# A change to a kernel

A Trainium2 kernel in raw Bass. Each change is traced through the code before it is run; then its result is given, and at the end why.

## The inputs

From the reference program:

~~~python
D_MODEL = 1024
BATCH = 1
SEQ = 256
DEPTH = 2
GRID_W = 64
CTX_LEN = 256
N_MIXERS = 2
D_FF = 4 * D_MODEL
N_MOD = 6
NORM_EPS = 1e-6
MLA_HEADS = 8
MLA_NOPE = 128
MLA_ROPE = 64
MLA_V = 128
MLA_Q_RANK = 384
MLA_KV_RANK = 256
ROPE_BASE = 10000.0
Q_BLOCK = 128
GLA_HEADS = 4
GLA_DK = D_MODEL // 2 // GLA_HEADS
GLA_DV = D_MODEL // GLA_HEADS
GLA_GATE_RANK = 16
GLA_TAU = 16.0
GLA_CHUNK = 64
D_FF_2 = 4 * D_MODEL
CONV_W = 3
ML_HEADS = 8
ML_DV = D_MODEL // ML_HEADS
ML_DQK = ML_DV // 2
ML_QK_COLS = 2 * ML_HEADS * ML_DQK
ML_QKV_COLS = ML_QK_COLS + ML_HEADS * ML_DV
ML_PROJ_COLS = ML_QKV_COLS + ML_HEADS * ML_DV
ML_CHUNK = 128
EPS = 1e-6
N_CONV_LAYERS = (DEPTH + N_MIXERS - 1) // N_MIXERS
N_MLSTM_LAYERS = DEPTH // N_MIXERS
_drawn_inputs = setup_inputs
def setup_inputs(seed=0):
    out = dict(first_inputs(seed))
    for name, value in second_inputs(seed + 1).items():
        if name != "x":
            out[name + "_2"] = value
    return out
def setup_inputs(seed=0):
    import zlib
    import numpy as np
    out = dict(_drawn_inputs(seed))
    spreads = {}
    factors = {'mla_g_q': 8.0,
     'mla_g_kv': 3.829,
     'gla_g_o': 46.477,
     'ml_norm_w_2': 50.682,
     'gla_b_gate': 3.088}
    for name, (base, spread) in spreads.items():
        noise = np.random.default_rng([zlib.crc32(name.encode()), seed]).standard_normal(out[name].shape)
        drawn = base * np.exp(spread * noise) if base else spread * noise
        out[name] = jnp.asarray(drawn.astype(out[name].dtype))
    for name, factor in factors.items():
        out[name] = (out[name] * factor).astype(out[name].dtype)
    return out
~~~

## The kernel

This version passes the check below. Parts that the changes do not touch are left out, as marked.

~~~python
import math
from contextlib import ExitStack
import numpy as np
import concourse.bass as bass
from concourse import mybir
F32 = mybir.dt.float32
F32R = mybir.dt.float32r
BF16 = mybir.dt.bfloat16
I32 = mybir.dt.int32
ALU = mybir.AluOpType
ACT = mybir.ActivationFunctionType
AX = mybir.AxisListType
D = 1024
# ... lines 14 to 22 left out
    at = [0]
    def add(name, a):
        full = np.zeros((128, a.shape[1]), np.float32)
# ... lines 26 to 56 left out
    half = 32
# ... lines 58 to 67 left out
class Table:
# ... lines 69 to 71 left out
    def put(self, key, mark):
        if self.counting:
            assert key not in self.value, key
            self.value[key] = mark
        assert self.value[key] == mark, key
    def __call__(self, *key):
        if self.counting and key not in self.value:
# ... lines 79 to 82 left out
        self.sem, self.at, self.n = sem, at, 0
    def up(self, *key, by=1):
        self.n += by
        if key:
            self.at.put(key, (self.sem, self.n))
        return self.sem, by
# ... lines 89 to 93 left out
    def wait_ge(self, sem, value):
        if value > self.seen.get(id(sem), 0):
            self.seen[id(sem)] = value
            self.e.wait_ge(sem, value)
class BankUse:
    def __init__(self, banks, key, b, n):
        self.banks, self.key, self.b, self.n = banks, key, b, n
# ... lines 101 to 105 left out
    def filled(self, part=0):
        return self.banks.full[self.b].up("full", part, *self.key)
    def full(self, part=0):
        return self.banks.at("full", part, *self.key)
# ... lines 110 to 115 left out
        self.aps, self.full, self.empty, self.at = aps, full, empty, at
# ... lines 117 to 121 left out
    def take(self, *key):
        b = self.queue.pop(0)
        n = self.uses[b]
        self.uses[b] += 1
        if self.at.counting:
            assert key not in self.place, key
            self.place[key] = (b, n)
        assert self.place[key] == (b, n)
        return BankUse(self, key, b, n)
# ... lines 131 to 133 left out
    def of(self, *key):
        b, n = self.place.get(key, (0, 0)) if self.at.counting else self.place[key]
        return BankUse(self, key, b, n)
class Ring:
    def __init__(self, bufs, at):
        self.bufs, self.at = bufs, at
# ... lines 140 to 144 left out
    def take(self, *key):
        i = self.n % len(self.bufs)
        self.n += 1
        self.place[key] = i
        self.order.append(key)
        return self.bufs[i]
# ... lines 151 to 156 left out
    def of(self, *key):
        return self.bufs[self.place.get(key, 0) if self.at.counting else self.place[key]]
# ... lines 159 to 161 left out
    def then_inc(self, sem, by=1):
        return self
    def wait_ge(self, sem, value):
        return self
    def dma_start(self, *a, **k):
        return self
# ... lines 168 to 171 left out
    def activation(self, *a, **k):
        return self
    def tensor_tensor(self, *a, **k):
        return self
    def tensor_scalar(self, *a, **k):
        return self
# ... lines 178 to 195 left out
def ada_units():
    units = []
    for li, part in ADA_ORDER:
        types = (1,) if (li in (1, 3) and part > 1) else (0, 1)
        if part == 0:
            units.append(((li, 0), ("none",), ("rows", li)))
        for ch in range(2):
            for kk in range(4):
                end = None
                if kk == 3:
                    end = ("finish", li, part, ch, types, ch == 1)
                elif part == 0 and ch == 0 and kk == 1:
                    end = ("columns", li)
# ... lines 209 to 211 left out
CHUNK = {(0, 1, 1): 0}
# ... lines 213 to 215 left out
class Walk:
    def __init__(self, n_blocks, split, unit, close):
        self.n_blocks, self.split, self.unit, self.close = n_blocks, split, unit, close
        self.at = self.cut = 0
        self.units = list(UNITS)
        self.open, self.done, self.closing = set(), set(), []
        self.lag, self.rate, self.credit = 3, 0.0, 0.0
        self.quiet = ()
        self.low_by_pool = False
    def step(self):
        key, unit, end = self.units.pop(0)
        self.unit(unit)
# ... lines 228 to 234 stand in the diff
            _, key, end = self.closing.pop(0)
            self.close(end)
            if end[0] == "finish" and end[5]:
# ... lines 238 to 245 left out
        if self.at in self.quiet:
# ... lines 247 to 259 left out
        for key in keys:
# ... lines 261 to 267 left out
    def cut_next(self, pool=False):
        if self.cut < self.n_blocks:
            self.split(self.cut, pool)
            self.cut += 1
    def take(self):
        n = self.at
        while self.cut < min(n + NSPL, self.n_blocks):
            self.cut_next(self.low_by_pool)
        self.at += 1
        self.pump()
        return n
# ... lines 279 to 301 left out
        for kk in range(0, D, 256):
# ... lines 303 to 335 left out
class Kern:
    def __init__(self, nc, A, out, ctx):
        self.A, self.out = A, out
        self.at = at = Table()
        self.ctx, self.nc = ctx, nc
        self.signals = []
        def sig(name):
            self.signals.append(Signal(ctx.enter_context(nc.semaphore(name)), at))
            return self.signals[-1]
        def sem(name):
            return ctx.enter_context(nc.semaphore(name))
# ... lines 347 to 353 stand in the diff
        self.pool_zero = sig("pool_zero")
        self.ada_early = [sig(f"ada_early{i}") for i in range(NADA)]
        self.ada_in = [sig(f"ada_in{i}") for i in range(NADA)]
        self.rows_in = sig("rows_in")
        self.mla_in, self.gla_in, self.gla_in2 = sig("mla_consts_in"), sig("gla_consts_in"), sig("gla_gate_in")
        self.conv_in, self.ml_in, self.ml_in2 = sig("conv_taps_in"), sig("mlstm_consts_in"), sig("mlstm_norm_in")
        self.out_done = sig("out_done")
# ... lines 361 to 366 stand in the diff
        self.y_gated, self.x_dve = sig("y_gated"), sig("x_dve")
        self.u_hi, self.u_sq, self.u_lo = sig("u_hi"), sig("u_sq"), sig("u_lo")
        self.act_own, self.dve_own, self.pool_own = sig("act_own"), sig("dve_own"), sig("pool_own")
        self.cq_scaled, self.cq_hi, self.o_hi, self.roped = sig("cq_scaled"), sig("cq_hi"), sig("o_hi"), sig("roped")
        self.score_max, self.p_exp, self.p_scaled = sig("score_max"), sig("p_exp"), sig("p_scaled")
        self.log_act, self.gate, self.decay, self.k_end = sig("log_act"), sig("gate"), sig("decay"), sig("k_end")
        self.qk_scaled, self.state, self.att = sig("qk_scaled"), sig("state"), sig("att")
# ... lines 374 to 378 left out
        self.zeroed, self.sigmoid = sig("zeroed"), sig("sigmoid")
        self.lay_out()
    def lay_out(self):
        nc, ctx, at = self.nc, self.ctx, self.at
        def sb(name, shape, dt=F32, stack=ctx):
            return stack.enter_context(nc.sbuf_tensor(name, shape, dt))
        self.X = sb("X", [128, 4, D])
# ... lines 386 to 400 stand in the diff
        self.minus_half = sb("minus_half", [128, 16])
        self.silu_t = self.Y[:, 3840:3936]
        self.bgc = sb("bgc", [128, 2, 80])
        self.mod = sb("mod", [128, 2, 4, 2, 8])
# ... lines 405 to 425 left out
        for li in range(4):
# ... lines 427 to 495 left out
        self.at.counting = False
    def cap(self, name):
        a, n = CONST_SLICES[name]
        return self.A["consts"][:, a:a + n]
# ... lines 500 to 521 left out
def pe_program(pe, k):
    w, ps, at = Waits(pe), k.banks, k.at
    HHL = (k.HH, k.HL)
# ... lines 525 to 534 left out
    def mm(o, st, mv, start=True, stop=True):
        return pe.matmul(o, st, mv, start=start, stop=stop, skip_group_check=True)
    def block_ready(n):
        w.wait_ge(*at("w hi", n))
        w.wait_ge(*at("w lo", n))
# ... lines 540 to 546 left out
    def close(c):
        if c[0] == "columns":
# ... lines 549 to 552 left out
            w.wait_ge(*at("ident"))
            pe.transpose(b[:, 0:48], k.gb[0:48, 0, 0:128], k.ident[0:48, 0:48])
            pe.transpose(b[:, 48:80], k.gb[0:32, 1, 0:128], k.ident[0:32, 0:32]).then_inc(*b.filled())
            ps.give(b)
        elif c[0] == "finish":
            li, part, ch, types = c[1:5]
            n = CHUNK[li, part, ch]
            w.wait_ge(*at("ada sum", n, 3))
            w.wait_ge(*at("ones"))
            if part in (2, 5):
# ... lines 563 to 579 stand in the diff
        for t in (hf * 2, hf * 2 + 1):
            for kp, b in zip(kps, bs):
                w.wait_ge(*b.before())
                w.wait_ge(*at("row", li, which, t, kp // 2))
                for j in range(2):
                    kk, c = kp * 2 + j, j * 256 + (t % 2) * 128
                    p = pe.transpose(b[:, c:c + 128], k.Y4[:, t, kk * 128:kk * 128 + 128], k.ident[:])
                if t % 2:
                    p.then_inc(*b.filled())
        return bs
    def hidden_ready(li, which):
        made = (0, 1) if which == 0 or LAYERS[li]["both"] else (1,)
        def ready(kt):
            for hf in made:
                w.wait_ge(*at("hidden", li, which, hf, kt // 2))
        return ready
    def proj_feat(key, nblocks, c0, c1, ready, first=0, late=None):
        for nb in range(first, first + nblocks):
            bs = [ps.take(*key, nb * 2), ps.take(*key, nb * 2 + 1)]
            for kk in range(2):
# ... lines 600 to 611 left out
                if kk == 0:
                    p.then_inc(*k.w_used.up("w used", n))
# ... lines 614 to 616 left out
    def proj_feat_halves(key, li, which, rest):
        slots = walk.take4(False)
        bs = [ps.take(*key, n) for n in range(4)]
        for hf in range(2):
            c = hf * 256
            for nb in range(2):
                for kk in range(2):
# ... lines 624 to 627 left out
                    for m in range(2):
                        b = bs[nb * 2 + m]
                        w.wait_ge(*b.before())
                        for q in range(4):
                            kt = kk * 4 + q
                            w.wait_ge(*at("hidden hi", li, which, hf, kt // 2))
# ... lines 634 to 640 left out
                    elif hf == 1:
                        p.then_inc(*k.w_used.up("w used", n))
# ... lines 643 to 645 left out
    def proj_tok_halves(key, tiles, li, which, rest):
        slots = walk.take4(False)
        bs = {t: ps.take(*key, 0, t) for t in tiles}
        for hf in range(len(tiles) // 2):
            for kk in range(4):
# ... lines 651 to 653 left out
                for t in (hf * 2, hf * 2 + 1):
                    w.wait_ge(*bs[t].before())
                    for q in range(2):
                        kt = kk * 2 + q
                        w.wait_ge(*at("hidden", li, which, hf, kk))
# ... lines 659 to 662 left out
                if kk < 3 and t == tiles[-1]:
                    p.then_inc(*k.w_used.up("w used", slots[kk]))
        block_used_with(slots[3], bs[tiles[-1]])
# ... lines 666 to 672 stand in the diff
            for kk in range(4):
                if kk in among:
                    among[kk]()
# ... lines 676 to 686 stand in the diff
                        p.then_inc(*bs[t].filled())
                if kk == 3:
                    block_used_with(n, bs[tiles[-1]])
                else:
                    p.then_inc(*k.w_used.up("w used", n))
            ps.give(*[bs[t] for t in tiles])
    def gate_proj(key, ready):
# ... lines 694 to 704 left out
    def proj_last(key, src, tiles, ready, off, among={}):
        H1, H2 = src
        li, part = key[1:]
        proj_tok(key, src, tiles, ready, nhs=(0,), off=off, among=among)
# ... lines 709 to 739 left out
        key, nxt = ("y", li, part), NEXT[li, part]
# ... lines 741 to 743 left out
        nli, which, both = nxt
# ... lines 745 to 754 left out
    def mlp(li):
        tiles = layer_tiles(li)
        c0, N = tiles[0] * 128, len(tiles) * 128
        UH, UL = k.U[li]
        ready = hidden_ready(li, 1)
        if N == 256:
            rest()
        for q in range(4):
# ... lines 763 to 765 left out
            elif q == 0:
                proj_feat(("u", li, q), 4, c0, c0 + N, lambda kt: w.wait_ge(*at("hidden hi", li, 1, 1, kt // 2)),
                          late=lambda kt: at("hidden", li, 1, 1, kt // 2))
            else:
                proj_feat(("u", li, q), 4, c0, c0 + N, ready)
            def u_ready(kt, q=q):
                w.wait_ge(*at("u lo", li, q, kt))
            if q < 3:
                proj_tok(("y", li, 5 if q == 3 else (5, q)), (UH, UL), tiles, u_ready, off=tiles[0])
            else:
# ... lines 776 to 782 stand in the diff
            w.wait_ge(*b.before())
            for t in range(4):
                if f == 5:
                    w.wait_ge(*ps.of("ckv", 0, t).is_empty())
                else:
                    w.wait_ge(*at("cq scaled", 0 if f < 3 else 1, t))
                p = pe.transpose(b[0:wd, t * 128:t * 128 + 128], k.CQ[:, t, f * 128:f * 128 + wd], k.ident[:])
            p.then_inc(*b.filled())
            ps.give(b)
        def rope(key, x, x_in):
# ... lines 793 to 795 left out
            mm(b[0:64, 0:256], k.rot, x[:, 256:512]).then_inc(*b.filled())
# ... lines 797 to 898 left out
    def gla():
        ready = hidden_ready(1, 0)
# ... lines 901 to 1018 left out
        def gated(fp):
# ... lines 1020 to 1037 left out
    def conv():
        ready = hidden_ready(2, 0)
# ... lines 1040 to 1056 left out
    def mlstm():
        ready = hidden_ready(3, 0)
# ... lines 1059 to 1235 left out
        for kk in range(4):
# ... lines 1237 to 1248 left out
    def columns(ch, part):
# ... lines 1250 to 1273 left out
    def last_columns():
# ... lines 1275 to 1279 left out
    for li in range(4):
# ... lines 1281 to 1290 left out
def act_program(act, k):
    w, ps, at = Waits(act), k.banks, k.at
    own = k.act_own
    def split(n, pool):
        m = math.prod(k.size(n))
        w.wait_ge(*at("raw", NDIRECT + n))
        if n >= NSPL:
            w.wait_ge(*at("w used", n - NSPL))
# ... lines 1299 to 1306 stand in the diff
        n = 1
        for d in src.shape[1:]:
            n *= d
        w.wait_ge(*junk_free[0])
        act.activation(k.junk[:, 0:n], src, ACT.Square, accum_out=dst).then_inc(*done.up())
# ... lines 1312 to 1314 left out
        for half in range(2):
# ... lines 1316 to 1318 left out
    def prep(li, which, t, x):
        for half in range(2):
            w.wait_ge(*x[half])
            sum_of_squares(k.X[:, t, half * 512:half * 512 + 512], k.xsq[:, t, half:half + 1], k.sq_sum)
        at.put(("x sq", li, which, t), k.sq_sum.last())
    def make(li, which, hf, kps=range(4)):
        pi = 2 * which
        for kp in kps:
            b = ps.of("h", li, which, hf, kp)
            t1 = k.ta.take("h", li, which, hf, kp)
            w.wait_ge(*b.full())
            w.wait_ge(*k.ta.before())
            for part in (pi + which, pi + which + 1):
                w.wait_ge(*(at("mod", li, part) if li + which else at("mod half", part, kp // 2)))
            for j in range(2):
                kk = kp * 2 + j
                a = act.activation(t1[:, j * 256:j * 256 + 256], b[:, j * 256:j * 256 + 256], ACT.Identity,
                                   scale=k.mod[:, li % 2, pi + 1, hf, kk:kk + 1], bias=k.mod[:, li % 2, pi, hf, kk:kk + 1])
            a.then_inc(*b.emptied())
# ... lines 1338 to 1359 left out
    def proj_tok(tiles, out, nhs=(0, 1), among={}):
        for nh in nhs:
            for kk in range(4):
                if kk in among:
                    among[kk]()
                walk.take()
            if 4 in among:
                among[4]()
            for t in tiles:
                out(nh, t)
    def proj_last(li, part, tiles):
        proj_tok(tiles, y_out(li, part), nhs=(0,))
# ... lines 1372 to 1375 left out
    def y_out(li, part):
        def out(nh, t):
            b = ps.of("y", li, part, nh, t)
            w.wait_ge(*(b.full() if part == 2 else b.is_empty()))
            src = b[:, :] if part == 2 else k.Y4[:, t, nh * 512:nh * 512 + 512]
# ... lines 1381 to 1431 left out
        tiles = layer_tiles(li)
# ... lines 1433 to 1545 left out
    def gla():
        def k_out(nh, t):
            if t % 2 == 0:
# ... lines 1549 to 1551 left out
                act.activation(dst, b[:, :], ACT.Copy).then_inc(*b.emptied())
        def v_out(nh, t):
            if t % 2 == 0:
# ... lines 1555 to 1557 left out
                act.activation(dst, b[:, :], ACT.Copy).then_inc(*b.emptied())
        def log_gates(ts):
# ... lines 1560 to 1564 left out
                w.wait_ge(*own.last())
                act.activation(g, g, ACT.Exp, scale=-1.0).then_inc(*own.up())
            w.wait_ge(*own.last())
# ... lines 1568 to 1574 stand in the diff
            act.activation(k.gqT[:, n, :], b[:, 0:256], ACT.Copy, scale=128.0 ** -0.5).then_inc(*b.emptied())
        proj_tok_halves([0, 1, 2, 3], k_out, rest)
        walk.take()
        proj_tok([0, 1, 2, 3], v_out, nhs=(0,))
        log_gates((0, 1))
        proj_tok([0, 1, 2, 3], v_out, nhs=(1,))
# ... lines 1581 to 1588 left out
        def decays(n):
# ... lines 1590 to 1593 left out
            if n == 0:
                w.wait_ge(*at("k end ctx", 1, 1))
# ... lines 1596 to 1603 left out
            if n >= 2:
                w.wait_ge(*at("k end used", n - 2))
# ... lines 1606 to 1638 left out
        def gated(fp):
# ... lines 1640 to 1642 left out
        walk.low_by_pool = True
# ... lines 1644 to 1650 left out
        walk.low_by_pool = False
        proj_last(1, 2, [2, 3])
    def conv():
        def c_out(n):
# ... lines 1655 to 1658 left out
            if g:
                w.wait_ge(*at("conv lo", n - 2))
            act.activation(k.cv[i][:], b[:, :], ACT.Copy).then_inc(*b.emptied())
        def b_out(n):
            w.wait_ge(*at("conv gated", n))
            act.activation(k.BH[:, n, :], k.cv[n % 2][:], ACT.Copy).then_inc(*k.conv_hi.up("conv hi", n))
# ... lines 1665 to 1674 left out
    def mlstm():
        def k_out(nh, t):
            if t % 2 == 0:
                b = ps.of("mk", nh, t)
                w.wait_ge(*b.full())
                act.activation(k.mKC[:, t, :], b[:, :], ACT.Copy).then_inc(*b.emptied())
        def v_out(nh, t):
            if t % 2 == 0:
# ... lines 1683 to 1685 left out
                act.activation(dst, b[:, :].rearrange("p (h n) -> p h n", h=4), ACT.Copy).then_inc(*b.emptied())
        proj_tok_halves([0, 1], k_out, rest)
        walk.take()
        def gates():
            fv = k.mgt[:, :, :, 8:16]
            w.wait_ge(*ps.of("mg").is_empty())
            act.activation(k.mfa[:], fv, ACT.Abs).then_inc(*own.up())
            w.wait_ge(*own.last())
# ... lines 1694 to 1700 stand in the diff
            if r:
                w.wait_ge(*ps.of("mcols", 0).full())
            act.activation(WK, AA, ACT.Exp, bias=k.msm[:, r, 1:2]).then_inc(*k.row_act.up("row wk", r))
            w.wait_ge(*at("row max", r))
            act.activation(WI, k.mM[0:8, r, :], ACT.Exp, scale=-1.0, bias=k.msm[:, r, 2:3])
            w.wait_ge(*at("row em", r))
            act.activation(EM, EM, ACT.Exp, scale=-1.0).then_inc(*k.row_act.up("rows exp", r))
        def q_out(n):
# ... lines 1709 to 1712 left out
            act.activation(k.mqT[64:128, 2 * n + 1, :], b[64:128, 0:256], ACT.Copy, scale=0.125).then_inc(*b.emptied())
        def nothing(n):
            pass
        def state(r, g2):
            b = ps.of("mC", r, g2)
            w.wait_ge(*b.full())
            act.activation(k.mC[:, r, g2 * 2:g2 * 2 + 2, :], b[:, 0:258].rearrange("p (h n) -> p h n", h=2),
                           ACT.Copy).then_inc(*b.emptied())
        proj_tok([0, 1, 2, 3], v_out, nhs=(0,), among={2: gates, 4: lambda: rows(0)})
        proj_feat(1, q_out)
        rows(1)
        proj_tok([0, 1, 2, 3], v_out, nhs=(1,), among={4: lambda: state(0, 0)})
# ... lines 1725 to 1759 left out
        def gated_high(fp):
            w.wait_ge(*at("mlstm z", fp))
            act.activation(k.mOH[:, fp * 2:fp * 2 + 2, :], k.mzt[fp % 2][:, :].rearrange("p (k n) -> p k n", k=2),
                           ACT.Copy).then_inc(*k.o_hi2.up("mlstm o hi", fp))
        walk.low_by_pool = True
# ... lines 1765 to 1785 left out
        walk.low_by_pool = False
# ... lines 1787 to 1790 left out
    def direct_out(ch, part):
        b = ps.of("direct", ch, part)
        w.wait_ge(*b.full())
# ... lines 1794 to 1807 stand in the diff
    walk.allow((0, 3), (0, 4), (0, 2))
    mixers = (mla, gla, conv, mlstm)
    for li in range(4):
# ... lines 1811 to 1821 left out
def dve_program(dve, k):
    w, ps, at = Waits(dve), k.banks, k.at
    own = k.dve_own
    def split(n, pool):
# ... lines 1826 to 1829 left out
        w.wait_ge(*at("w hi", n))
        dve.tensor_tensor(k.wl[n % NSPL][:, 0:m], k.raw[(NDIRECT + n) % NRAW][:, 0:m], k.wh[n % NSPL][:, 0:m].bitcast(F32),
                          ALU.subtract).then_inc(*k.w_lo.up("w lo", n))
    added = {}
    def unit(u):
        if u[0] != "add":
            return
        li, part, ch, kk, types = u[1:]
        n = CHUNK[li, part, ch]
        m = n * 4 + kk
        w.wait_ge(*at("ada in", m))
        for q in range(2):
            for ty in types:
# ... lines 1843 to 1845 left out
                if kk == 0 and q == 0:
                    w.wait_ge(*at("silu"))
                    if n >= 2:
                        w.wait_ge(*at("acc used", n - 2))
                    i = dve.tensor_scalar(o, k.ada[m % NADA][:, q, :], cc, None, ALU.mult)
                else:
                    w.wait_ge(*added[ty])
                    i = dve.scalar_tensor_tensor(out=o, in0=k.ada[m % NADA][:, q, :], scalar=cc, in1=o, op0=ALU.mult, op1=ALU.add)
                if q == 1 and ty == types[-1]:
                    i.then_inc(*k.ada_sum.up("ada sum", n, kk))
# ... lines 1856 to 1859 left out
    def columns_out(li, part, b, at_col, cols, types):
# ... lines 1861 to 1865 left out
        for i, ty in enumerate(types):
# ... lines 1867 to 1873 left out
                w.wait_ge(*own.last())
            if part in (1, 4):
                dve.scalar_tensor_tensor(out=o, in0=o, scalar=1.0, in1=k.bgc[:, li % 2, g0:g0 + 4], op0=ALU.add,
# ... lines 1877 to 1883 stand in the diff
        elif c[0] == "finish":
            li, part, ch, types, last = c[1:]
            if part in (2, 5):
                for ty in types:
                    b = ps.of("gate", li, part, ch, ty)
                    o = k.G[:, ty, ch * 512:ch * 512 + 512]
                    w.wait_ge(*b.full())
                    w.wait_ge(*at("gate in", li, part, ch))
                    dve.tensor_tensor(o, b[:, :], k.gb[:, 0, :], ALU.add).then_inc(*b.emptied())
                    w.wait_ge(*b.is_empty())
                    dve.scalar_tensor_tensor(out=o, in0=o, scalar=32.0, in1=k.gb[:, 1, :], op0=ALU.mult,
# ... lines 1895 to 1901 stand in the diff
                elif last:
                    at.put(("mod", li, part), done)
    walk = Walk(len(k.blocks), split, unit, close)
    def mean(dst, parts, *key):
        dve.tensor_scalar(dst, parts[:, 0:1], parts[:, 1:2], D * EPS, ALU.add, ALU.add).then_inc(*k.mean_in.up("mean", *key))
    def prep(li, which, t, by_act=False):
        w.wait_ge(*at("x sq", li, which, t))
        mean(k.st[:, t, 2:3], k.xsq[:, t, :], "x", li, which, t)
        if by_act:
            return
        w.wait_ge(*at("rstd", "x", li, which, t))
        for half in range(2):
            c = half * 512
            dve.tensor_scalar(k.Y4[:, t, c:c + 512], k.X[:, t, c:c + 512], k.st[:, t, 3:4], 32.0, ALU.mult,
                              ALU.mult).then_inc(*k.row_made.up("row", li, which, t, half))
    def make(li, which, hf, kps=range(4)):
        for kp in kps:
            b = ps.of("h", li, which, hf, kp)
            t3 = k.ta.of("h", li, which, hf, kp)[:, :].rearrange("p (k n) -> p k n", k=2)
            oh = k.HH[:, kp * 2:kp * 2 + 2, hf * 256:hf * 256 + 256]
            ol = k.HL[:, kp * 2:kp * 2 + 2, hf * 256:hf * 256 + 256]
            w.wait_ge(*b.is_empty())
            dve.tensor_copy(oh, t3).then_inc(*k.hidden_hi.up("hidden hi", li, which, hf, kp))
            w.wait_ge(*k.hidden_hi.last())
            dve.tensor_tensor(ol, t3, oh.bitcast(F32), ALU.subtract).then_inc(*k.hidden.up("hidden", li, which, hf, kp))
            k.ta.free_after(("h", li, which, hf, kp), ("hidden", li, which, hf, kp))
    def gated(li, part, t):
# ... lines 1929 to 1932 left out
    def residual(li, part, t):
        w.wait_ge(*at("rstd", "y", li, part, t))
        for half in range(2):
            w.wait_ge(*at("gated", li, part, half, t))
# ... lines 1937 to 1961 left out
    def proj_tok(tiles, out, nhs=(0, 1), among={}):
        for nh in nhs:
            for kk in range(4):
                if kk in among:
                    among[kk]()
                walk.take()
            if 4 in among:
                among[4]()
            for t in tiles:
                out(nh, t)
    def proj_last(li, part, tiles):
        proj_tok(tiles, y_out(li, part), nhs=(0,))
# ... lines 1974 to 2016 left out
    def transition(li, part, allowed):
# ... lines 2018 to 2046 left out
            tile_done(li, part, 3)
            return
        gated(li, part, 2)
# ... lines 2050 to 2062 stand in the diff
            nli, which, allowed = pending.pop()
            make(nli, which, 1)
            walk.allow(*allowed)
    def mlp(li):
        tiles = layer_tiles(li)
# ... lines 2068 to 2071 left out
        for q in range(4):
            def u_out(n, q=q):
                t2 = k.tp.of("u", li, q, n)
                w.wait_ge(*at("u hi", li, q, n))
                dve.tensor_tensor(UL[:, n, 0:N], t2[:, 0:N], UH[:, n, 0:N].bitcast(F32),
                                  ALU.subtract).then_inc(*k.u_lo.up("u lo", li, q, n))
# ... lines 2078 to 2087 left out
    def mla():
# ... lines 2089 to 2091 left out
        def mean_square(j, n):
            w.wait_ge(*at("cq sq", j))
            dve.tensor_scalar(k.st_cq[:, j, 1, :], k.st_cq[:, j, 0, :], 1.0 / n, EPS, ALU.mult,
                              ALU.add).then_inc(*k.mean_in.up("mean", "cq", j))
        def normed(j, c0, n):
            w.wait_ge(*at("rstd", "cq", j))
# ... lines 2098 to 2110 left out
        proj_tok([0, 1, 2, 3], nothing, nhs=(0,))
        mean_square(0, 384)
        normed(0, 0, 384)
        proj_tok([0, 1, 2, 3], nothing, nhs=(0,))
# ... lines 2115 to 2190 left out
    def gla():
# ... lines 2192 to 2216 left out
        proj_tok([0, 1, 2, 3], v_out, nhs=(0,))
# ... lines 2218 to 2220 left out
        proj_tok([0, 1, 2, 3], v_out, nhs=(1,))
# ... lines 2222 to 2305 left out
        def gated(fp):
# ... lines 2307 to 2322 left out
        walk.low_by_pool = True
# ... lines 2324 to 2330 left out
        walk.low_by_pool = False
# ... lines 2332 to 2385 left out
    def mlstm():
# ... lines 2387 to 2467 left out
        proj_tok([0, 1, 2, 3], v_out, nhs=(0,), among={2: gates, 4: lambda: rows(0)})
# ... lines 2469 to 2475 left out
        proj_tok([0, 1, 2, 3], v_out, nhs=(1,), among={4: second_keys})
# ... lines 2477 to 2534 left out
        def gated(fp):
# ... lines 2536 to 2548 left out
        def gated_low(fp):
            z = k.mzt[fp % 2]
            w.wait_ge(*at("mlstm o hi", fp))
            dve.tensor_tensor(k.mOL[:, fp * 2:fp * 2 + 2, :], z[:, :].rearrange("p (k n) -> p k n", k=2),
                              k.mOH[:, fp * 2:fp * 2 + 2, :].bitcast(F32), ALU.subtract).then_inc(*k.o_lo2.up("mlstm o lo", fp))
        walk.low_by_pool = True
# ... lines 2555 to 2580 left out
        gated(2)
        means(3)
        gated_low(2)
        normed(3)
        gated(3)
# ... lines 2586 to 2591 stand in the diff
    w.wait_ge(*own.last())
    dve.reciprocal(k.silu_t[:, 64:96], k.silu_t[:, 32:64]).then_inc(*own.up())
    w.wait_ge(*own.last())
    dve.tensor_tensor(k.sc[:].rearrange("p a k -> p (a k)"), b[:, 0:32], k.silu_t[:, 64:96], ALU.mult).then_inc(*b.emptied())
    at.put(("silu",), b.is_empty())
    def direct_out(ch, part):
        b = ps.of("dcol", ch, part)
        bv = b[:, 0:8].rearrange("p (m t) -> p t m", t=2)
        at.put(("mod half", part, ch), columns_out(0, part, b, ch * 4, [bv[:, ty, :] for ty in range(2)], (0, 1)))
    unit(("add", 0, 1, 1, 0, (0, 1)))
    prep(0, 0, 0)
    unit(("add", 0, 1, 1, 1, (0, 1)))
    prep(0, 0, 1)
    close(("columns", 0))
    b = ps.of("gcol")
# ... lines 2607 to 2624 stand in the diff
    mixers = (mla, gla, conv, mlstm)
    for li in range(4):
        walk.enter(li, 0)
# ... lines 2628 to 2637 left out
def pool_program(pool, k):
    w, ps, at, A = Waits(pool), k.banks, k.at, k.A
    own = k.pool_own
# ... lines 2641 to 2643 left out
    def split(n, here):
# ... lines 2645 to 2648 left out
        w.wait_ge(*at("w hi", n))
        pool.tensor_tensor(k.wl[n % NSPL][:, 0:m], k.raw[(NDIRECT + n) % NRAW][:, 0:m], k.wh[n % NSPL][:, 0:m].bitcast(F32),
                           ALU.subtract).then_inc(*k.w_lo_pool.up("w lo", n))
    def load(li, part, ch, kk):
        m = CHUNK[li, part, ch] * 4 + kk
        c0 = part * D + ch * 512
        src = layer(li, "w")[kk * 256:kk * 256 + 256, c0:c0 + 512].rearrange("(k p) n -> p k n", p=128)
        if m >= NADA:
            w.wait_ge(*at("ada sum", (m - NADA) // 4, (m - NADA) % 4))
        pool.dma_start(k.ada[m % NADA][:], src).then_inc(*k.ada_in[m % NADA].up("ada in", m, by=16))
    def unit(u):
        if u[0] != "add":
            return
        li, part, ch, kk, types = u[1:]
# ... lines 2663 to 2679 left out
    def gate_in(li, part, ch):
# ... lines 2681 to 2687 left out
        src = layer(li, "g")[gi][ch * 512:ch * 512 + 512].partition_broadcast(128)
        pool.dma_start(k.gb[:, 1, :], src).then_inc(*k.rows_in.up("gate in", li, part, ch, by=16))
        gb_used[:] = [("gate rows", li, part, ch)]
    walk = Walk(len(k.blocks), split, unit, close)
    def takes(n):
        for _ in range(n):
# ... lines 2694 to 2697 left out
        for _ in range(3):
# ... lines 2699 to 2709 left out
    def prep(li, which, t, by_act=False):
        power(t, 2, "x", li, which, t)
        if by_act:
            w.wait_ge(*at("rstd", "x", li, which, t))
            pool.tensor_scalar(k.st[:, t, 3:4], k.st[:, t, 3:4], 32.0, None, ALU.mult).then_inc(*k.rstd_in.up("root 32", li, which, t))
# ... lines 2715 to 2735 left out
        for _ in range(3):
# ... lines 2737 to 2787 left out
        walk.low_by_pool = True
# ... lines 2789 to 2791 left out
        walk.low_by_pool = False
# ... lines 2793 to 2797 left out
    def mlstm():
        halves(rest)
        w.wait_ge(*ps.of("mk", 0, 1).full())
        pool.dma_start(k.msk[:].rearrange("p a b n -> p (a b n)"), k.cap("mmask")).then_inc(*k.ml_in.up(by=16))
        w.wait_ge(*at("gated", 2, 5, 1, 1))
# ... lines 2803 to 2809 left out
        pool.dma_start(k.sel[0:8].rearrange("p a n -> p (a n)"), k.cap("sel")[0:8, :]).then_inc(*k.ml_in.up(by=16))
# ... lines 2811 to 2826 left out
        walk.low_by_pool = True
# ... lines 2828 to 2832 left out
                walk.take()
        walk.take()
        gate(3)
# ... lines 2836 to 2842 stand in the diff
    pool.memset(k.krT[64:128, :], 0.0)
    pool.memset(k.qr[0][64:128, :], 0.0)
    pool.memset(k.qr[1][64:128, :], 0.0).then_inc(*k.pool_zero.up("rope rows"))
    w.wait_ge(*at("rope rows"))
    pool.dma_start(k.cs[:, 0, :], k.cap("cos")[0:64, :]).then_inc(*k.mla_in.up(by=16))
    pool.dma_start(k.cs[:, 1, :], k.cap("sin")[0:64, :]).then_inc(*k.mla_in.up(by=16))
    pool.dma_start(k.grow[0:3, :], A["mla_g_q"][0].rearrange("(r p) -> r p", p=128)).then_inc(*k.mla_in.up(by=16))
    pool.dma_start(k.grow[3:5, :], A["mla_g_kv"][0].rearrange("(r p) -> r p", p=128)).then_inc(*k.mla_in.up("mla gains", by=16))
# ... lines 2851 to 2858 stand in the diff
        walk.enter(li, 0)
        mixers[li]()
        transition(li, 2, [(li, 5)])
# ... lines 2862 to 2871 left out
def sp_program(sp, k):
    w, at, A = Waits(sp), k.at, k.A
    sp.dma_start(k.ident[:], k.cap("ident")).then_inc(*k.ident_in.up("ident", by=16))
    for i, name in enumerate(("c_ctx", "c", "c_ctx_2", "c_2")):
        sp.dma_start(k.crow[:, i, :], A[name]).then_inc(*k.c_in.up(by=16))
# ... lines 2877 to 2879 left out
    def direct(j):
        if j >= NRAW:
            w.wait_ge(*at("direct used", j - NRAW))
        sp.dma_start(k.raw[j % NRAW][:].rearrange("p (k n) -> p k n", k=2),
                     ada_block(j % 4, (j // 4 % 2) * D + (j // 8) * 512)).then_inc(*k.raw_in[j % NRAW].up("raw", j, by=16))
    def added(kk):
        if kk >= NADA:
            w.wait_ge(*at("ada sum", 0, kk - NADA))
        sp.dma_start(k.ada[kk % NADA][:], ada_block(kk, D + 512)).then_inc(*k.ada_early[kk % NADA].up("ada in", kk, by=16))
    def stream(t):
        x = A["ctx"] if t < 2 else A["x"]
        sp.dma_start(k.X[:, t, :], x[(t % 2) * 128:(t % 2) * 128 + 128, :]).then_inc(*k.x_in[t].up("x0", t, by=16))
# ... lines 2892 to 2920 left out
        to = k.raw[j % NRAW][:, 0:a * c].rearrange("p (a n) -> p a n", a=a)
# ... lines 2922 to 2927 left out
        for half in range(2):
# ... lines 2929 to 2932 left out
def build(nc, A, out):
    with ExitStack() as ctx:
# ... lines 2935 to 2943 left out
        def _(e):
            sp_program(e, k)
        @block.gpsimd
        def _(e):
            pool_program(e, k)
        @block.scalar
        def _(e):
            act_program(e, k)
        @block.vector
        def _(e):
            dve_program(e, k)
        @block.tensor
        def _(e):
# ... lines 2957 to 2983 left out
~~~

## The check

Each version is built for the chip and then run in the instruction-level simulator with its race detector on. The run must end, and the outputs must be finite and agree with the reference within bounds. A version can fail by a data race, a semaphore race, a deadlock, NaN or inf, wrong values, a read of memory that it has not written, or a refusal by the build. The simulator fills memory that was never written with NaN and refuses most reads of bytes that still belong to an earlier tile.

## Change 1, to the kernel above

~~~diff
--- before.py
+++ after.py
@@ -228,7 +228,13 @@
         for c in self.closing:
             c[0] -= 1
         self.flush(0)
-        if end is not None:
+        if end is not None and end[0] == "finish" and end[2] not in (2, 5) and len(end[4]) == 2:
+            self.closing.append([self.lag, key, end[:4] + ((0,), False)])
+            self.closing.append([self.lag + 1, key, end[:4] + ((1,), end[5])])
+        elif end is not None:
+            if end[0] == "finish" and end[2] in (2, 5):
+                self.closing.append([1, key, ("leading",) + end[1:5] + (False,)])
+                self.closing.append([2, key, ("low",) + end[1:5] + (False,)])
             self.closing.append([self.lag, key, end])
     def flush(self, limit):
         while self.closing and self.closing[0][0] <= limit:
@@ -347,7 +353,7 @@
         aps = [ctx.enter_context(nc.psum_tensor(f"bank{i}", [128, 512], F32)) for i in range(8)]
         self.banks = Banks(aps, [sig(f"bank_full{i}") for i in range(8)], [sem(f"bank_empty{i}") for i in range(8)], at)
         self.blocks = list(weight_stream(A))
-        self.ident_in, self.ones_in, self.c_in = sig("ident_in"), sig("ones_in"), sig("c_in")
+        self.ident_in, self.c_in = sig("ident_in"), sig("c_in")
         self.x_in = [sig(f"x_in{t}") for t in range(4)]
         self.ctx2_in = sig("ctx2_in")
         self.raw_in = [sig(f"raw_in{i}") for i in range(NRAW)]
@@ -361,6 +367,7 @@
         self.w_hi, self.w_lo, self.w_lo_pool, self.w_used = sig("w_hi"), sig("w_lo"), sig("w_lo_pool"), sig("w_used")
         self.silu, self.direct_used = sig("silu"), sig("direct_used")
         self.ada_sum, self.bias_cols, self.mod_done, self.gate_rows = sig("ada_sum"), sig("bias_cols"), sig("mod_done"), sig("gate_rows")
+        self.sum_hi, self.sum_lo = sig("sum_hi"), sig("sum_lo")
         self.mean_in, self.rstd_in = sig("mean_in"), sig("rstd_in")
         self.sq_sum, self.row_made, self.row_by_act = sig("sq_sum"), sig("row_made"), sig("row_by_act")
         self.hidden_hi, self.hidden = sig("hidden_hi"), sig("hidden")
@@ -386,15 +393,20 @@
         self.HH, self.HL = sb("HH", [128, 8, 512], F32R), sb("HL", [128, 8, 512], F32R)
         self.Y = sb("Y", [128, 4224])
         self.Y4 = self.Y[:, 0:4096].rearrange("p (t n) -> p t n", t=4)
-        self.G = sb("G", [128, 2, D])
+        with ExitStack() as s1:
+            self.G = sb("G", [128, 2, D], F32, s1)
+        self.Gh = sb("Gh", [128, 2, D], F32R)
         self.raw = [sb(f"raw{i}", [128, 1024]) for i in range(NRAW)]
         self.wh = [sb(f"wh{i}", [128, 1024], F32R) for i in range(NSPL)]
         self.wl = [sb(f"wl{i}", [128, 1024], F32R) for i in range(NSPL)]
         self.ada = [sb(f"ada{i}", [128, 2, 512]) for i in range(NADA)]
-        self.acc = sb("acc", [128, 2, 2, 512])
+        with ExitStack() as s1:
+            self.acc = sb("acc", [128, 2, 2, 512], F32, s1)
+        self.accl = sb("accl", [128, 2, 2, 512], F32R)
         self.gb = sb("gb", [128, 2, 512])
         self.drow = [[self.G[0:2, ch, part * 512:part * 512 + 512] for part in range(2)] for ch in range(2)]
-        self.ident, self.ones = sb("ident", [128, 128]), sb("ones", [128, 128])
+        self.ident = sb("ident", [128, 128])
+        self.ones = sb("ones", [128, 128], F32R)
         self.ta = Ring([sb(f"ta{i}", [128, 512]) for i in range(2)], at)
         self.tp = Ring([sb(f"tp{i}", [128, 512]) for i in range(2)], at)
         self.sc = sb("sc", [128, 4, 8])
@@ -563,17 +575,21 @@
                 for ty in types:
                     b = ps.take("gate", li, part, ch, ty)
                     w.wait_ge(*b.before())
-                    mm(b[:, :], k.ones[:], k.acc[:, n % 2, ty, :]).then_inc(*b.filled())
+                    w.wait_ge(*at("sum hi", n, ty))
+                    mm(b[:, :], k.ones[:], k.Gh[:, ty, ch * 512:ch * 512 + 512], True, False)
+                    w.wait_ge(*at("sum lo", n, ty))
+                    mm(b[:, :], k.ones[:], k.accl[:, n % 2, ty, :], False, True).then_inc(*b.filled())
                     ps.give(b)
             else:
-                b = ps.take("mod", li, part, ch)
+                b = ps.take("mod", li, part, ch, types[0])
                 w.wait_ge(*b.before())
                 for i, ty in enumerate(types):
                     for m in range(4):
-                        p = mm(b[:, i * 4 + m:i * 4 + m + 1], k.acc[:, n % 2, ty, m * 128:m * 128 + 128], k.ones[:, 0:1])
+                        p = mm(b[:, i * 4 + m:i * 4 + m + 1], k.acc[:, n % 2, ty, m * 128:m * 128 + 128], k.ones[:, 0:1].bitcast(F32))
                 p.then_inc(*b.filled())
                 ps.give(b)
-            at.put(("acc used", n), b.full())
+            if types[-1] == 1:
+                at.put(("acc used", n), b.full())
     walk = Walk(len(k.blocks), split, unit, close)
     def make(li, which, hf, kps=range(4)):
         bs = [ps.take("h", li, which, hf, kp) for kp in kps]
@@ -666,7 +682,7 @@
         walk.cut_next()
         walk.cut_next()
         ps.give(*[bs[t] for t in tiles])
-    def proj_tok(key, src, tiles, ready, nhs=(0, 1), width=512, off=0, among={}):
+    def proj_tok(key, src, tiles, ready, nhs=(0, 1), width=512, off=0, among={}, ready_tile=None):
         H1, H2 = src
         for nh in nhs:
             bs = {t: ps.take(*key, nh, t) for t in tiles}
@@ -676,11 +692,16 @@
                 n = walk.take()
                 wh, wl = block_ready(n)
                 for t in tiles:
+                    if (kk, t) in among:
+                        among[kk, t]()
                     w.wait_ge(*bs[t].before())
                     o = (t - off) * 128
                     for q in range(2):
                         kt = kk * 2 + q
-                        ready(kt)
+                        if ready_tile is not None:
+                            ready_tile(kt, t)
+                        else:
+                            ready(kt)
                         p = mm3(bs[t][:, 0:width], (H1[:, kt, o:o + 128], H2[:, kt, o:o + 128]),
                                 (wh[:, q, 0:width], wl[:, q, 0:width]), kt == 0, kt == 7)
                     if kk == 3:
@@ -776,7 +797,8 @@
                 proj_last(("y", li, 5), (UH, UL), tiles, u_ready, tiles[0])
     def mla(last_columns):
         ready = hidden_ready(0, 0)
-        proj_tok(("cq",), HHL, [0, 1, 2, 3], ready, nhs=(0,), width=384, among={2: last_columns})
+        proj_tok(("cq",), HHL, [0, 1, 2, 3], ready, nhs=(0,), width=384, among={(1, 2): last_columns},
+                 ready_tile=lambda kt, t: w.wait_ge(*at("hidden", 0, 0, t // 2, kt // 2)))
         def turned(f):
             wd = 128 if f < 5 else 64
             b = ps.take("cqT", f)
@@ -1299,8 +1321,22 @@
         act.activation(k.wh[n % NSPL][:, 0:m], k.raw[(NDIRECT + n) % NRAW][:, 0:m], ACT.Copy).then_inc(*k.w_hi.up("w hi", n))
     def unit(u):
         pass
+    gate_before = {}
     def close(c):
-        pass
+        if c[0] == "leading":
+            li, part, ch, types = c[1:5]
+            n = CHUNK[li, part, ch]
+            w.wait_ge(*at("ada sum", n, 3))
+            for ty in types:
+                if (ch, ty) in gate_before:
+                    for t in range(2):
+                        w.wait_ge(*at("gated", *gate_before[ch, ty], ch, ty * 2 + t))
+                else:
+                    for half in range(2 if ch == 0 else 1):
+                        w.wait_ge(*ps.of("dcol", ch, half).full())
+                gate_before[ch, ty] = li, part
+                act.activation(k.Gh[:, ty, ch * 512:ch * 512 + 512], k.acc[:, n % 2, ty, :],
+                               ACT.Copy).then_inc(*k.sum_hi.up("sum hi", n, ty))
     walk = Walk(len(k.blocks), split, unit, close)
     junk_free = [(None, 0)]
     def sum_of_squares(src, dst, done):
@@ -1568,7 +1604,7 @@
             w.wait_ge(*at("ones"))
             for r, t in steps:
                 g = k.gx[:, r, t, :]
-                act.activation(g, g, ACT.Ln, bias=k.ones[:, 0:1]).then_inc(*k.log_act.up("log act", r, t))
+                act.activation(g, g, ACT.Ln, bias=k.ones[:, 0:1].bitcast(F32)).then_inc(*k.log_act.up("log act", r, t))
         def q_out(n):
             b = ps.of("gq", n)
             w.wait_ge(*b.full())
@@ -1694,7 +1730,7 @@
             act.activation(k.mfa[:], k.mfa[:], ACT.Exp, scale=-1.0).then_inc(*own.up())
             w.wait_ge(*own.last())
             w.wait_ge(*at("ones"))
-            act.activation(k.mfa[:], k.mfa[:], ACT.Ln, bias=k.ones[:, 0:1]).then_inc(*own.up("forget log"))
+            act.activation(k.mfa[:], k.mfa[:], ACT.Ln, bias=k.ones[:, 0:1].bitcast(F32)).then_inc(*own.up("forget log"))
         def rows(r):
             AA, WK, WI, EM = k.mrw[:, 1, :], k.mrw[:, 2, :], k.mrw[:, 0, :], k.mrw[:, 1, :]
             w.wait_ge(*at("row neg max", r))
@@ -1794,14 +1830,16 @@
         act.activation(k.drow[ch][part], b[0:2, :], ACT.Copy).then_inc(*b.emptied())
     prep(0, 0, 0, [at("x0", 0)] * 2)
     direct_out(0, 0)
-    for t in range(1, 3):
+    prep(0, 0, 1, [at("x0", 1)] * 2)
+    direct_out(0, 1)
+    for t in range(2, 4):
         prep(0, 0, t, [at("x0", t)] * 2)
-    direct_out(0, 1)
-    prep(0, 0, 3, [at("x0", 3)] * 2)
-    for hf in range(2):
-        make(0, 0, hf, range(0, 2))
+    make(0, 0, 0, range(0, 2))
+    walk.cut_next()
+    make(0, 0, 1, range(0, 2))
     walk.cut_next()
     direct_out(1, 0)
+    walk.cut_next()
     walk.cut_next()
     make(0, 0, 0, range(2, 4))
     make(0, 0, 1, range(2, 4))
@@ -1877,7 +1915,15 @@
                                          op1=ALU.mult).then_inc(*k.mod_done.up())
         return k.mod_done.last() if part in (1, 4) else b.is_empty()
     def close(c):
-        if c[0] == "columns":
+        if c[0] == "low":
+            n, ch, types = CHUNK[c[1:4]], c[3], c[4]
+            for ty in types:
+                o = k.acc[:, n % 2, ty, :]
+                w.wait_ge(*at("ada sum", n, 3))
+                w.wait_ge(*at("sum hi", n, ty))
+                dve.tensor_tensor(k.accl[:, n % 2, ty, :], o, k.Gh[:, ty, ch * 512:ch * 512 + 512].bitcast(F32),
+                                  ALU.subtract).then_inc(*k.sum_lo.up("sum lo", n, ty))
+        elif c[0] == "columns":
             b = ps.of("cols", c[1])
             w.wait_ge(*b.full())
             dve.tensor_copy(k.bgc[:, c[1] % 2, :], b[:, 0:80]).then_inc(*b.emptied())
@@ -1895,7 +1941,7 @@
                                              op1=ALU.mult).then_inc(*k.gate_rows.up())
                 at.put(("gate rows", li, part, ch), k.gate_rows.last())
             else:
-                b = ps.of("mod", li, part, ch)
+                b = ps.of("mod", li, part, ch, types[0])
                 done = columns_out(li, part, b, ch * 4, [b[:, i * 4:i * 4 + 4] for i in range(2)], types)
                 if li == 0 and part < 2:
                     at.put(("mod half", part, ch), done)
@@ -2050,13 +2096,16 @@
         residual(li, part, 2)
         walk.cut_next()
         prep(nli, which, 2)
+        if not which:
+            walk.cut_next()
         walk.ensure((nli, 3 * which), (nli, 3 * which + 1))
         y_out(li, part)(1, 3)
         gated(li, part, 3)
         residual(li, part, 3)
         walk.cut_next()
         prep(nli, which, 3)
-        walk.cut_next()
+        if which:
+            walk.cut_next()
         pending.append((nli, which, allowed))
     def rest():
         while pending:
@@ -2586,6 +2635,8 @@
         gated_low(3)
         walk.low_by_pool = False
         proj_last(3, 2, [2, 3])
+    w.wait_ge(*at("ident"))
+    dve.tensor_scalar(k.ones[:], k.ident[:], 0.0, 1.0, ALU.mult, ALU.add).then_inc(*own.up("ones"))
     b = ps.of("silu")
     w.wait_ge(*at("silu exp"))
     dve.tensor_scalar(k.silu_t[:, 32:64], k.silu_t[:, 0:32], 1.0, None, ALU.add).then_inc(*own.up())
@@ -2607,18 +2658,19 @@
     w.wait_ge(*b.full())
     dve.tensor_copy(k.gcol[:], b[:, 0:5]).then_inc(*b.emptied())
     direct_out(0, 0)
-    prep(0, 0, 2)
     direct_out(0, 1)
-    prep(0, 0, 3)
+    for t in range(2, 4):
+        prep(0, 0, t)
     make(0, 0, 0, range(0, 2))
     unit(("add", 0, 1, 1, 2, (0, 1)))
-    make(0, 0, 1, range(0, 1))
     walk.cut_next()
-    make(0, 0, 1, range(1, 2))
+    make(0, 0, 1, range(0, 2))
     walk.cut_next()
     unit(("add", 0, 1, 1, 3, (0, 1)))
+    walk.cut_next()
     direct_out(1, 0)
     close(("finish", 0, 1, 1, (0, 1), False))
+    walk.cut_next()
     make(0, 0, 0, range(2, 4))
     make(0, 0, 1, range(2, 4))
     walk.allow((0, 3), (0, 4), (0, 2))
@@ -2836,7 +2888,6 @@
         root(3)
         walk.low_by_pool = False
         proj_last(3, 2)
-    pool.dma_start(k.ones[:], k.cap("ones")).then_inc(*k.ones_in.up("ones", by=16))
     pool.memset(k.minus_half[:], -0.5).then_inc(*own.up())
     w.wait_ge(*own.last())
     close(("rows", 0))
@@ -2851,8 +2902,8 @@
     for t in range(4):
         prep(0, 0, t)
     w.wait_ge(*at("raw", NDIRECT))
-    walk.cut_next()
-    walk.cut_next()
+    for _ in range(4):
+        walk.cut_next()
     walk.allow((0, 3), (0, 4), (0, 2))
     mixers = (mla, gla, conv, mlstm)
     for li in range(4):
~~~

### Trace

1. Hunks in order.
- `Walk.step`: a two-type finish outside parts 2 and 5 becomes closings at lag and lag+1; gate finishes gain "leading" (lag 1) and "low" (lag 2).
- `Kern`: drops `ones_in`; adds `sum_hi`, `sum_lo`.
- `lay_out`: `G` and `acc` come from a stack that closes at once, then `Gh` and `accl` (F32R, same shapes); `ones` becomes F32R.
- PE finish: gate sum is two F32R matmuls; "mod" banks are keyed by `types[0]`; "acc used" is put only when `types[-1] == 1`.
- PE `proj_tok`: `ready_tile`, and tuple keys in `among`; `mla` uses both.
- ACT: `close` does "leading"; two Ln biases are bitcast; the opening is reordered and has four cuts.
- DVE: `close` does "low"; "mod" key; one transition cut moves when `which` is 0; `ones` is computed; the opening is reordered.
- Pool: loses the `ones` DMA; four cuts.

2. Closings. After the split, `end[:4] + ((0,), False)` has six fields, as `li, part, ch, types, last = c[1:]` and `end[5]` need. The head test `self.closing[0][0] <= limit` is FIFO. Gate entries are 1, 2, 3, split ones 3, 4: ascending. Can an older entry of 4 block a new 1? A chunk's finish comes every four units; an entry appended at step s with 4 reaches 0 at s+4, and `flush(0)` stands before the new append. "leading" and "low" never mark a key done, since only "finish" does.

3. Double put of keys. `put` asserts a key is new. Does `("mod half", part, ch)` get put twice? It needs li 0 and part below 2. The only such summed chunk is `CHUNK = {(0, 1, 1): 0}`, closed by hand with types `(0, 1)` and not through `step`. One put. `("mod", li, part)` is put under `last`, false for type 0. "acc used" is put once: type sets end in 1, except the split `(0,)`, which is skipped.

4. Is the one "mod" mark enough for both types? Type 0's columns are written earlier on the same DVE queue than type 1's, and the mark belongs to the later close. The Trainium skill's PSUM page calls VectorE's queue strict FIFO, and the mark rides on the later engine instruction itself. The type 0 bank has its own key and bank on both sides: `ps.take("mod", ..., types[0])` and `ps.of(..., types[0])`.

5. Overlap of `G`/`Gh`, 8192 bytes a partition each. Stack allocation gives `Gh` the bytes that `G` gave up; likewise `accl` on `acc`. Cycle for gate chunk n:
- ACT waits "ada sum" n,3, reads `acc`, writes `Gh`, raises "sum hi".
- DVE waits "sum hi", writes `accl` = acc − Gh in place, element by element, raises "sum lo".
- PE waits "sum hi", multiplies `Gh` with start; waits "sum lo", multiplies `accl` with stop, fills the bank.
- DVE waits `b.full()` and overwrites `G`.
Each arrow has a wait. Numerically hi + lo equals the sum closely, and `G` is rewritten only after PE has read `Gh`.

6. Reuse of `acc`. Chunk n+2 at kk 0 waits "acc used" n, PE's bank full for the last type. PE reached it after both "sum hi" and "sum lo", so ACT's and DVE's reads are covered. In the mod case type 0's matmuls precede type 1's on PE; the Trainium skill's TensorE page says matmuls complete in program order. The type 1 close falls at step s+4 at the latest, before n+2 begins, so DVE's wait does not outrun PE's close.

7. ACT overwriting a live `G`. Later rounds wait `at("gated", *gate_before[ch, ty], ch, ty * 2 + t)`, matching the key `("gated", li, part, half, t)` in `residual`; type 0 owns tiles 0, 1 and type 1 tiles 2, 3. For layers 1 and 3, types `(1,)` leave `gate_before[ch, 0]` at the previous layer, the true last reader.

8. First round. `drow[ch][part] = G[0:2, ch, part*512...]`, so "leading" (ch 0, ty 1) writes over drow[1][0], which PE reads for `dcol(1, 0)`. The waits name `dcol(0, 0)` and `dcol(0, 1)` only. A race? Before `walk.allow`, ACT runs `make(0, 0, 0, range(2, 4))`, waiting `at("mod half", part, kp // 2)` with kp//2 = 1, parts 0 and 1. "mod half" (0, 1) is DVE's `direct_out(1, 0)`, which reads that dcol bank after PE filled it. PE's read is therefore finished; that wait closes it. drow[1][1] is never used, because chunk (1,1) is the summed one.

9. `ones`. DVE waits "ident" and computes ident × 0 + 1 into F32R, raising "ones" on `dve_own`. PE's finish and both Ln users still wait `at("ones")`. Fp32 uses are bitcast: `k.ones[:, 0:1].bitcast(F32)` beside F32 `acc`. The gate matmuls have F32R on both sides, each produced by an F32R write. The removed Pool DMA had no wait attached.

10. Opening order. DVE now does `direct_out(0, 1)` before `prep(0, 0, 2)`. Could PE want row 2 before dcol(0,1)? Old DVE made row 3 after `direct_out(0, 1)`, and PE's transpose loop takes t 2 then 3 in one pass, so PE could not have required hf 1 first. ACT's cuts 0, 1 precede `direct_out(1, 0)` and cuts 2, 3 follow it, before any wait on "mod half" 1. DVE's cut 2 precedes its `direct_out(1, 0)`; ACT reaches its own cut 2 without needing that. Cuts 2 and 3 need NSPL of at least 4; the value is left out, though `take4` holds four slots.

11. `mla`. With kt//2 = kk, tiles 0, 1 need hidden hf 0 and tiles 2, 3 hf 1. The callback at (1, 2) runs once only hf 0 kp 0, 1 and hf 1 kp 0 have been demanded; DVE has made kp 0, 1 of both halves without needing the last columns. The kp 2 requirement begins at kk 2, after the callback. All 128-row ranges stay matched: t//2 is the half.

12. Transition. DVE's cut moves ahead of `ensure` when `which` is 0, so it waits for one "w hi" sooner. Total cuts are unchanged. ACT's transition lines are left out, so the order there is not shown. Bank rotation with the extra take is likewise partly hidden; each take is still guarded by `b.before()`.

13. Weighing. No fault follows from the printed lines. The riskiest new access is ACT's `Gh` write over drow and old gates, closed by the "mod half" wait and by the "gated" waits. The remaining risk is a deadlock through the unseen transition order or the bank rotation. The forecast is a pass.

Verdict before the run: it passes the check (chance of passing: 75 in 100).

### Result

The version passed the check. It also gave the right result on a Trainium2 chip.

## Why change 1 passed

A near version read memory that it had not written, or went out of bounds:

~~~text
RuntimeError: Attempt to read data for sbuf tensor G (id: 10) accessed memory that's potentially conflicting with
  - Gh (line 391, 
~~~

From that version to this one (the hunks that bear on the fault; 9 others are left out):

~~~diff
--- before.py
+++ after.py
@@ -1927,5 +1922,5 @@
                 w.wait_ge(*at("ada sum", n, 3))
                 w.wait_ge(*at("sum hi", n, ty))
-                dve.tensor_tensor(k.accl[:, n % 2, ty, :], o, k.G[:, ty, ch * 512:ch * 512 + 512],
+                dve.tensor_tensor(k.accl[:, n % 2, ty, :], o, k.Gh[:, ty, ch * 512:ch * 512 + 512].bitcast(F32),
                                   ALU.subtract).then_inc(*k.sum_lo.up("sum lo", n, ty))
         elif c[0] == "columns":
~~~

The weak place is the aliasing: `self.G` is taken on `s1`, which closes at once, and `self.Gh` takes its bytes. ACT's "leading" writes a gate sum into `k.Gh[:, ty, ch * 512:ch * 512 + 512]`. From then until DVE's "finish" writes `o = k.G[...]`, those bytes belong to `Gh`, and they must be read under that name.

The DVE "low" close runs inside that interval, after "sum hi". This version subtracts `k.Gh[:, ty, ch * 512:ch * 512 + 512].bitcast(F32)`. The near version subtracted the same slice as `k.G[...]`, and its message names exactly that pair: a read of `G` that conflicts with `Gh`. It is the one `G` read that the differing lines replace.

The rule comes from the message and the stated check: most reads through one tensor are refused while the bytes hold another's data. Both slices have the same address and width, so on a chip the near read would likely fetch the same values (not run).

Later readers of `G` are safe because "finish" waits `b.full()`, which PE raises only after multiplying `Gh`, and then writes `G` before the second instruction reads it. The accumulator's own pair is kept likewise: `accl` is written from `acc` only after ACT has read it, and only `accl` is read by PE for a gate.

The trace in hindsight. The forecast was right. Step 5 decided it: it set out the chain "sum hi", "sum lo", `b.full()` and recorded the subtraction as acc − Gh, the operand that matters. It did not ask under which name the shared bytes may be read, so the near version's fault was passed by rather than closed. Step 8 rested on the left-out lines of `columns_out` for the wait on the dcol bank; steps 10 and 12 named NSPL, ACT's transition order and the bank rotation as unseen. The pass shows that those hidden parts give no deadlock or race in the simulator, and the chip run gave the right result.

To carry over. When one tensor is laid over another's freed bytes, list each read between the new tensor's write and the old one's next write, and check that it uses the name of the last writer, even where address and values are equal.
